# A change to a kernel

A Trainium2 kernel in raw Bass. Each change is traced through the code before it is run; then its result is given, and at the end why.

## The inputs

From the reference program:

~~~python
D_MODEL = 1024
BATCH = 1
SEQ = 256
DEPTH = 2
GRID_W = 64
CTX_LEN = 256
EPS = 1e-6
ROPE_THETA = 10000.0
F32 = jnp.float32
A_HEADS = 4
A_QK_DIM = 64
A_V_DIM = 2 * A_QK_DIM
A_WIDTH = A_HEADS * A_V_DIM
A_PROJ = 2 * (A_HEADS * 2 * A_QK_DIM) + A_WIDTH
Q_BLOCK = 128
B_HEADS = 8
B_HEAD = 64
B_WIDTH = B_HEADS * B_HEAD
B_DECAY_LORA = 64
B_AAA_LORA = 64
B_GATE_LORA = 128
B_GN_EPS = 64e-5
B_PROJ = 3 * B_WIDTH + B_DECAY_LORA + B_AAA_LORA + B_GATE_LORA
C_HEADS = 8
C_HEAD = 64
C_WIDTH = C_HEADS * C_HEAD
C_GROUPS = 2
C_REP = C_HEADS // C_GROUPS
C_STATE = 128
C_CONV = 5
C_CHUNK = 128
C_CONV_DIM = C_WIDTH + 2 * C_GROUPS * C_STATE
C_PROJ = C_WIDTH + C_CONV_DIM + 2 * C_HEADS
D_HEADS = 4
D_KEY = 64
D_VAL = 128
D_WIDTH = D_HEADS * D_VAL
D_GATE_LORA = 16
D_GATE_TAU = 16.0
D_CHUNK = 64
D_PROJ = 2 * D_HEADS * D_KEY + 2 * D_WIDTH + D_GATE_LORA
MLP_HIDDEN = 4 * D_MODEL
EVEN_IN = A_PROJ + B_PROJ
ODD_IN = C_PROJ + D_PROJ
MIX_WIDTH = A_WIDTH + B_WIDTH
def setup_inputs(seed=0):
    out = dict(first_inputs(seed))
    for name, value in second_inputs(seed + 1).items():
        if name != "x":
            out[name + "_2"] = value
    return out
def setup_inputs(seed=0):
    import zlib
    import numpy as np
    out = dict(_drawn_inputs(seed))
    spreads = {}
    factors = {'l0_norm1': 3.296,
     'l0_lam_q1': 4.634,
     'l0_lam_q2': 64.0,
     'l0_lam_k2': 4.171,
     'l0_subln': 10.654,
     'l0_w2_f': 8.0,
     'l0_w2_b': 8.0,
     'l0_a0': 8.0,
     'l0_k_k': 10.434,
     'l0_k_a': 3.922,
     'l0_lnx_w': 7.284,
     'l0_lnx_b': 43.844,
     'l1_conv_b': 6.772,
     'l1_d_skip': 200.0,
     'l1_ssm_norm': 28.752,
     'l1_gk_b_f': 8.0,
     'l1_gk_b_b': 8.0,
     'l1_gla_norm': 43.996,
     'sink_2': 8.0,
     'l0_norm2': 3.631,
     'l1_norm2': 5.185,
     'l1_dt_bias_f': 26.616,
     'l1_dt_bias_b': 29.624,
     'l1_a_log_b': 26.816,
     'l1_a_log_f': 8.0}
    for name, (base, spread) in spreads.items():
        noise = np.random.default_rng([zlib.crc32(name.encode()), seed]).standard_normal(out[name].shape)
        drawn = base * np.exp(spread * noise) if base else spread * noise
        out[name] = __import__('jax').numpy.asarray(drawn.astype(out[name].dtype))
    for name, factor in factors.items():
        out[name] = (out[name] * factor).astype(out[name].dtype)
    return out
~~~

## The kernel

This version passes the check below. Parts that the changes do not touch are left out, as marked.

~~~python
from contextlib import ExitStack
import numpy as np
import concourse.bass as bass
from concourse import mybir
F32 = mybir.dt.float32
F32R = mybir.dt.float32r
I32 = mybir.dt.int32
ALU = mybir.AluOpType
ACT = mybir.ActivationFunctionType
LOG_EXP = "natural_log_exp_and_others"
AX_X = mybir.AxisListType.X
P = 128
D = 1024
KT = D // P
LAT = 256
TOK = 512
CH = 128
NCH = TOK // CH
HID = 4096
FF = 2816
SLOTS = 4
SW = 256
EPS = 1e-6
# ... lines 24 to 26 left out
C_IDENT, C_ONES, C_BLK, C_LE, C_GE = (P * n for n in range(5))
# ... lines 28 to 31 left out
HALF = 64
# ... lines 33 to 136 left out
        self.net, self.nc, self.name, self.sems = net, net.nc, name, []
    def sem(self, what):
        s = self.nc.alloc_semaphore(f"{self.name}_{what}")
        self.sems.append(s)
        return s
# ... lines 142 to 155 left out
        self.net.cleared = self.sems
class Chain:
    def __init__(self, engine, sem):
        self.engine, self.sem, self.n = engine, sem, 0
    def __call__(self, step):
        self.n += 1
        step.then_inc(self.sem, 1)
        self.engine.wait_ge(self.sem, self.n)
    def later(self, step):
        self.n += 1
        step.then_inc(self.sem, 1)
        return self.n
    def until(self, n):
        self.engine.wait_ge(self.sem, n)
class Weights:
    def __init__(self, loops, tail, slot, kts=(KT,) * SLOTS, depth=1):
        self.loops, self.tail, self.slot, self.kts, self.depth = loops, tail, slot, kts, depth
# ... lines 173 to 176 left out
def columns(w, first, count):
    view = w[:, first:first + count].rearrange("(t k) (n m) -> n k t m", k=P, m=SW)
    return Weights(count // SW // SLOTS, count // SW % SLOTS, lambda i, s: view[SLOTS * i + s])
def joined(a, b):
    n, count = SLOTS * a.loops + a.tail, SLOTS * (a.loops + b.loops) + a.tail + b.tail
    def slot(i, s):
# ... lines 183 to 193 left out
class Net:
# ... lines 195 to 205 left out
        self.PT = sb("PT", [P, 32, TOK])
# ... lines 207 to 223 left out
        self.SC = sb("SC", [P, 9240])
# ... lines 225 to 235 left out
    def const(self, at, width=P):
        return self.CONST[:, at:at + width]
# ... lines 238 to 252 left out
    def fetch(self, sync, w, i, s):
        view = self.RING[:, s, 0:w.kts[s] * SW].rearrange("p (t m) -> p t m", m=SW)
        sync.dma_start(view, w.slot(i, s)).then_inc(self.ring_loaded[s], 16)
    def spent(self, w):
        for s in range(SLOTS):
            self.ring_base[s] += 16 * (w.loops + (s < w.tail))
def feed(net, sp, w, used, following, straight=False):
# ... lines 260 to 283 left out
def three_passes(net, bank, s, m, kt, x, at, n, start, stop):
    high, low = net.high(s, m)[:, kt, :], net.low(s, kt, m)
    x_high, x_low = x.high[:, at, 0:n], x.low[:, at, 0:n]
    net.nc.tensor.matmul(bank[:, 0:n], high, x_high, start=start, stop=False)
# ... lines 288 to 294 stand in the diff
                                                 for what in ("summed", "copied", "folded"))
        self.views = [net.ins[f"l{n}_mod_w"].rearrange("(t k) (n m) -> n k t m", k=P, m=SW) for n in range(2)]
        self.c = net.SC[:, 8440:8696].rearrange("p (t m) -> p t m", m=32)
        self.rows = net.SC[:, 8700:8956]
        self.sums = net.ps[7][:, 0:SW]
        self.columns = net.ps[7][:, 256:512].rearrange("p (t n) -> p t n", n=2)
        self.base = list(net.ring_base)
    def spent(self, first, last):
        for n in range(first, last + 1):
            self.net.ring_base[n % SLOTS] += 16
    def resume(self, first):
        self.base = [self.net.ring_base[s] - 16 * (first // SLOTS) for s in range(SLOTS)]
    def fetch(self, sp, n):
        s, half = n % SLOTS, self.ALL // 2
        view = self.net.RING[:, s, :].rearrange("p (t m) -> p t m", m=SW)
        sp.dma_start(view, self.views[n // half][n % half]).then_inc(self.net.ring_loaded[s], 16)
# ... lines 311 to 321 left out
    def copy(self, act, n):
        act.wait_ge(self.summed, n + 1)
        if n:
            act.wait_ge(self.folded, n)
        act.activation(self.rows, self.sums, ACT.Copy).then_inc(self.copied, 1)
    def fold(self, pe, n, first):
        pe.wait_ge(self.copied, n + 1)
# ... lines 329 to 331 left out
        last.then_inc(self.folded, 1)
    def bias(self, dve, stage, first, last):
        stage_first, stage_last = stage
        dve.wait_ge(self.folded, stage_last + 1)
        count, layer, of = 2 * (last + 1 - first), 2 * first // 48, 2 * (first - stage_first)
        at = COL[f"l{layer}_mod_b"] + 2 * first - 48 * layer
        return self.nc.vector.tensor_tensor(self.net.MOD[:, 2 * first:2 * last + 2, :], self.columns[:, of:of + count, :],
                                            self.net.PAR[:, at:at + count].unsqueeze(2).to_broadcast([P, count, 2]),
                                            ALU.add)
    def gain(self, layer, half):
        net, gain, at = self.net, COL[f"l{layer}_norm{half + 1}"], 48 * layer + 24 * half + 8
# ... lines 343 to 346 left out
    def __init__(self, net, st, name, w, x, before=None, parted=False, banks=8):
        self.net, self.w, self.x, self.before, self.parted, self.banks = net, w, x, before, parted, banks
# ... lines 349 to 368 left out
        net, s = self.net, q % SLOTS
# ... lines 370 to 379 left out
        net, s = self.net, q % SLOTS
# ... lines 381 to 392 left out
    def passes(self, q, m, kt, tokens, start=None, stop=None):
        net, s, depth, bank = self.net, q % SLOTS, self.w.depth, self.bank(q, m, tokens)
# ... lines 395 to 402 left out
    def half(self, pe, q, m, tokens, wait=None):
        self.ready(pe, q, m)
        for kt in range(self.w.kts[q % SLOTS]):
# ... lines 406 to 409 left out
class Lead:
    TOKENS = (slice(0, LAT), slice(LAT, TOK))
    def __init__(self, net, st, layer, half):
        self.net, self.layer, self.half = net, layer, half
        name = f"lead{layer}{half}"
        self.lat_done, self.squared, self.summed, self.rstd_ready, self.scaled, self.high_ready, self.split_ready = (
            st.sem(f"{name}_{what}") for what in ("lat_done", "squared", "summed", "rstd_ready", "scaled",
                                                  "high_ready", "split_ready"))
# ... lines 418 to 440 left out
    def roots_and_highs(self, act, between=None):
        net, link = self.net, Chain(act, self.act_own)
        for j, tokens in enumerate(self.TOKENS):
# ... lines 444 to 446 left out
            for t in range(KT):
                act.wait_ge(self.scaled, KT * j + t + 1)
                act.activation(net.OR[:, t, tokens], net.HT[:, t, tokens], ACT.Identity,
                               bias=self.shift(t, j)).then_inc(self.high_ready, 1)
# ... lines 451 to 455 left out
        net, tokens = self.net, self.TOKENS[j]
# ... lines 457 to 460 left out
        net, tokens = self.net, self.TOKENS[j]
# ... lines 462 to 476 left out
    HT, PT, OT = net.HT[:, :, :], net.PT[:, :, :], net.OT[:, :, :]
# ... lines 478 to 669 left out
class OddInputs:
    def __init__(self, net, st, odd):
        self.net, self.odd, self.ssd, self.gla = net, odd, SsdMemory(net), GlaMemory(net)
# ... lines 673 to 686 left out
        self.bias = lambda d, t: net.par("l1_gk_b_f" if d == 0 else "l1_gk_b_b", t)
# ... lines 688 to 693 left out
        net, nc, ssd = self.net, self.net.nc, self.ssd
# ... lines 695 to 725 left out
    def logs(self, act, d):
        gate = self.gla.cum[:, d].rearrange("p t c m -> p t (c m)")
        for t in range(2):
            act.wait_ge(self.gate_raw, 2 * d + t + 1)
            act.activation(gate[:, t, :], self.gate_bank(t), ACT.Abs, bias=self.bias(d, t)).then_inc(self.gate_abs, 1)
        act.wait_ge(self.gate_abs, 2 * d + 2)
        self.chain(act.activation(gate, gate, ACT.Exp, scale=-1.0))
        act.activation(gate, gate, ACT.Ln, bias=1.0).then_inc(self.log_ready, 1)
    def on_act(self, act, q):
        net, ssd = self.net, self.ssd
# ... lines 736 to 758 left out
    def convolve(self, dve, link, t):
        net, width = self.net, self.ssd.widths[t]
        slot, half = (2, t - 6) if t >= 6 else (4 + t // 2, t % 2)
# ... lines 762 to 764 left out
        dve.wait_ge(self.odd.taken, 2 * slot + half + 1)
        link(dve.tensor_scalar(acc, x, tap(2), None, ALU.mult))
        for k in (0, 1, 3, 4):
            o = k - 2
            to, of = slice(max(0, -o), LAT - max(0, o)), slice(max(0, o), LAT - max(0, -o))
# ... lines 770 to 779 left out
    def sum_logs(self, dve, link, d):
# ... lines 781 to 783 left out
        for t in range(2):
            for c in range(NCH):
                into, of = cum[:, t, c, :], low[:, t, CH * c:CH * c + CH]
                if d:
                    into, of = into[:, ::-1], of[:, ::-1]
# ... lines 789 to 791 left out
        net, ssd = self.net, self.ssd
# ... lines 793 to 838 left out
class Renewal:
    def __init__(self, net, st, name, y_gains, gains, y=None):
        self.net, self.y, self.y_gains, self.gains = net, y, y_gains, gains
# ... lines 842 to 851 left out
    def add_first_squares(self, pool, link, part):
        of = self.y or self.x
# ... lines 854 to 864 left out
    def square_last(self, act, n, of):
        act.activation(self.last_squares[n], of, ACT.Square).then_inc(self.last_square, 1)
# ... lines 867 to 882 left out
    def renew(self, dve, link, between={}):
        vector, x, y = self.net.nc.vector, self.x, self.y
        dve.wait_ge(self.root_ready, 1)
        def scale(t):
            into = y[t] if y else x[t]
            step = vector.scalar_tensor_tensor(into, into, self.y_gains[t], self.r1, ALU.mult, ALU.mult)
            return link.later(step) if y else step.then_inc(self.renewed, 1)
# ... lines 890 to 927 left out
class Recall:
    def __init__(self, net, st):
        self.net = net
        (self.rows_in, self.turned, self.copied, self.squared, self.summed_up, self.summed, self.root_ready) = (
            st.sem(f"memory_{what}") for what in ("rows_in", "turned", "copied", "squared", "summed_up", "summed",
                                                  "root_ready"))
        self.rows = net.XT[:, :, LAT:TOK]
# ... lines 935 to 940 left out
    def turn(self, pe, f):
        if f == 0:
            pe.wait_ge(self.rows_in, 32)
        if f >= 2:
            pe.wait_ge(self.copied, f - 1)
# ... lines 946 to 950 left out
    def copy(self, act, f):
        act.wait_ge(self.turned, f + 1)
        act.activation(self.raw[:, f, :], self.net.ps[6 + f % 2][:, 0:LAT], ACT.Copy).then_inc(self.copied, 1)
    def square(self, act, f):
        if f == 0:
            act.wait_ge(self.turned, KT)
            act.wait_ge(self.copied, KT)
# ... lines 958 to 966 left out
    def sum_up(self, pe):
        pe.wait_ge(self.summed_up, 1)
        pe.wait_ge(self.copied, KT)
# ... lines 970 to 972 left out
        into = SecondMemory(self.net).memory_root
        act.wait_ge(self.summed, 1)
        link(act.activation(into, self.net.ps[7][:, 0:LAT], ACT.Ln, scale=1.0 / D, bias=self.net.eps(EPS)))
        act.activation(into, into, ACT.Exp, scale=-0.5).then_inc(self.root_ready, 1)
class RecallSplit:
    def __init__(self, net, st, layer):
        self.net, self.mem = net, SecondMemory(net)
# ... lines 980 to 991 left out
        super().__init__(net, st, name, w, x, before, banks=6)
# ... lines 993 to 1018 left out
        net = self.net
# ... lines 1020 to 1026 left out
    for n, kt in enumerate(order):
# ... lines 1028 to 1037 left out
    into = net.XT[:, tile, 0:LAT]
# ... lines 1039 to 1055 left out
    HT, PT, OT = net.HT[:, :, :], net.PT[:, :, :], net.OT[:, :, :]
# ... lines 1057 to 1226 left out
class LatentLead:
    def __init__(self, net, st, layer, half):
        self.net, self.layer, self.half = net, layer, half
# ... lines 1230 to 1265 left out
    def highs(self, act, between={}):
        for t in range(KT):
            act.wait_ge(self.scaled, t + 1)
            act.activation(self.net.OR[:, t, 0:LAT], self.net.HT[:, t, 0:LAT], ACT.Identity,
                           bias=self.shift(t)).then_inc(self.high_ready, 1)
# ... lines 1271 to 1273 left out
        net, vector = self.net, self.net.nc.vector
# ... lines 1275 to 1286 left out
class SecondMixers:
    def __init__(self, net, st, layer, squares):
        self.net, self.nc, self.mem, self.layer, self.squares = net, net.nc, SecondMemory(net), layer, squares
        mem = self.mem
        self.heads = []
# ... lines 1292 to 1302 left out
        sem = lambda what: st.sem(f"mixers_{what}")
# ... lines 1304 to 1330 left out
    def on_pe(self, pe):
        net, nc, mem = self.net, self.nc, self.mem
# ... lines 1333 to 1375 left out
        def weigh(pair):
            pe.wait_ge(self.shares_copied, pair + 1)
            for u, _ in halves(pair):
                self.wait_copy(pe, u)
            for kt in range(2):
                for u, rows in halves(pair):
                    last = nc.tensor.matmul(self.out_bank(u)[rows, 0:LAT], self.heads[u][2][:, kt, :],
                                            mem.prob_t[:, u % 4, LAT * kt:LAT * kt + LAT], start=(kt == 0), stop=(kt == 1))
            last.then_inc(self.out_ready, 1)
# ... lines 1385 to 1423 left out
    def on_act(self, act, between={}):
        net, mem = self.net, self.mem
        def exps(u):
            act.wait_ge(self.max_ready, u + 1)
            for t in range(2):
                prob = mem.prob[:, u % 4, t, :]
                of, by = ((prob, 1.0) if self.has_sink(u) else
# ... lines 1431 to 1433 left out
            if self.has_sink(u):
                act.activation(mem.stat[:, u, 4:6], mem.stat[:, u, 0:2], ACT.Exp,
                               bias=self.heads[u][3]).then_inc(self.exp_ready, 1)
        def copy(u):
            act.wait_ge(self.turned, u + 1)
            if u >= 4:
                act.wait_ge(self.out_ready, u // 2 - 1)
            act.activation(mem.prob_t[:, u % 4, :], self.turned_bank(u)[:, :], ACT.Copy).then_inc(self.copied_by_act, 1)
# ... lines 1442 to 1486 left out
    def on_dve(self, dve, link):
        net, nc, mem = self.net, self.nc, self.mem
# ... lines 1489 to 1525 left out
        def copy(u):
            dve.wait_ge(self.turned, u + 1)
            if u >= 4:
                dve.wait_ge(self.out_ready, u // 2 - 1)
            nc.vector.tensor_copy(mem.prob_t[:, u % 4, :], self.turned_bank(u)[:, :]).then_inc(self.copied_by_dve, 1)
# ... lines 1531 to 1559 left out
def second_layer_stage(net, layer, w_out, w_ffn_in, w_ffn_out, w_in, following):
    nc, mem = net.nc, SecondMemory(net)
    PT, OT = net.PT[:, :, :], net.OT[:, :, :]
# ... lines 1563 to 1565 left out
    last = layer == 1
# ... lines 1567 to 1571 left out
    with Stage(net, f"second_layer{layer}") as st:
# ... lines 1573 to 1592 left out
        turned, copied, stored = st.sem("turned"), [st.sem(f"copied{a}") for a in range(2)], st.sem("stored")
        at_gates, at_down = out.total, out.total + gates.total
        at_in = at_down + down.total
        rows = PT[:, 16:20, :].rearrange("p t m -> p (t m)").rearrange("p (a d) -> p a d", a=2)
        @st.sync
        def _(sp):
            for n, part in enumerate(run):
                part.fetch_all(sp, run[n + 1].w if n + 1 < len(run) else following)
            if last:
                for n in range(4):
                    a, at = n % 2, 512 * (n // 2)
                    sp.wait_ge(copied[a], n // 2 + 1)
# ... lines 1605 to 1660 left out
        def _(act):
            link = Chain(act, act_own)
            load_log_exp(net, act)
            def root(g):
                act.wait_ge(group_summed, g + 1)
                link(act.activation(group_roots[g], group_banks[g], ACT.Ln, scale=1.0 / (P * len(groups[g])),
                                    bias=net.eps(EPS)))
# ... lines 1668 to 1715 left out
            if last:
                for n in range(2):
                    act.wait_ge(turned, 2 * n + 2)
                    act.activation(rows[:, 1, 512 * n:512 * n + 512], net.ps[1 + 2 * n][:, :],
                                   ACT.Copy).then_inc(copied[1], 1)
        @st.vector
        def _(dve):
# ... lines 1723 to 1774 left out
            if last:
                for n in range(2):
                    dve.wait_ge(turned, 2 * n + 1)
                    nc.vector.tensor_copy(rows[:, 0, 512 * n:512 * n + 512], net.ps[2 * n][:, :]).then_inc(copied[0], 1)
def first_stage(net, mod, w_in):
    nc, ins, n_first = net.nc, net.ins, mod.FIRST
    rows = net.PT[:, 31, 0:3 * P].rearrange("p (g m) -> p g m", m=P)
    tokens = net.PT[:, 0:2 * NCH, :].rearrange("p t m -> p (t m)").rearrange("p (t d) -> p t d", d=D)
    square, rstd = net.PT[:, 8:10, :].rearrange("p t m -> p (t m)"), net.PT[:, 30, :]
    sums, roots = net.SC[:, 8960:8964], net.SC[:, 8964:8968]
    mod_rows = [mod.rows, net.SC[:, 8968:9224]]
    spread, sections = net.ps[6][:, :], net.ps[6][:, 0:4 * n_first].rearrange("p (k n) -> p k n", n=2)
    slots = [n for p in range(n_first // 2) for n in (p, n_first // 2 + p)]
    landing = [net.PT[:, 16 + 4 * n:20 + 4 * n, :].rearrange("p t m -> p (t m)") for n in range(3)]
    HT, HR, OR = net.HT[:, :, :], net.HR[:, :, :], net.OR[:, :, :]
# ... lines 1790 to 1795 stand in the diff
        x_in, slot_in = [st.sem(f"x{t}_in") for t in range(NCH)], [st.sem(f"slot{n}_in") for n in range(3)]
        rows_in = [st.sem(f"rows{g}_in") for g in range(2)]
# ... lines 1798 to 1803 stand in the diff
            st.sem("shifted_by_dve"), st.sem("shifted_by_act"), st.sem("high_ready"), st.sem("split_ready"))
        lam_exp, lam_sums, own, act_own = st.sem("lam_exp"), st.sem("lam_sums"), st.sem("dve_own"), st.sem("act_own")
# ... lines 1806 to 1811 left out
        def fetch_rows(queue, some):
            for g, r, name, count in some:
# ... lines 1814 to 1820 left out
        def _(sp):
# ... lines 1822 to 1825 left out
            for k, n in enumerate(slots):
                if k >= 3:
                    sp.wait_ge(mod.summed, k - 2)
                sp.dma_start(landing[k % 3].rearrange("p (t m) -> p t m", m=SW), mod.views[0][n]).then_inc(slot_in[k % 3], 16)
# ... lines 1830 to 1841 left out
        def _(pool):
# ... lines 1843 to 1854 left out
            pool.wait_ge(mod.summed, n_first)
            for into, of in small:
                pool.dma_start(into, of).then_inc(smalls_in, 16)
# ... lines 1858 to 1864 left out
        def _(pe):
            ident = net.const(C_IDENT)
            def add(k):
                pe.wait_ge(slot_in[k % 3], 16 * (k // 3 + 1))
                if k:
                    pe.wait_ge(mod.copied, k)
# ... lines 1871 to 1876 left out
            def fold(k):
                pe.wait_ge(mod.copied, k + 1)
# ... lines 1879 to 1883 left out
                last.then_inc(mod.folded, 1)
# ... lines 1885 to 1906 left out
            pe.wait_ge(copied, 2)
# ... lines 1908 to 1920 left out
            pe.wait_ge(copied, len(copies_by_dve))
# ... lines 1922 to 1952 left out
                    products(q, m, (4, 5))
# ... lines 1954 to 1962 stand in the diff
                    turn_rows(1, net.ps[6])
# ... lines 1964 to 1967 left out
        def _(act):
            link = Chain(act, act_own)
# ... lines 1970 to 1973 left out
            def copy(k):
                act.wait_ge(mod.summed, k + 1)
                if k > 1:
                    act.wait_ge(mod.folded, k - 1)
                act.activation(mod_rows[k % 2], mod.sums, ACT.Copy).then_inc(mod.copied, 1)
            def operand(p):
# ... lines 1980 to 1982 left out
                for j, at in parts:
                    h = HT[:, t, at:at + LAT]
                    act.activation(h, h, ACT.Identity, scale=net.AFF[:, 0, t, j:j + 1],
                                   bias=net.MOD[:, t, j:j + 1]).then_inc(shifted_by_act, 1)
# ... lines 1987 to 2007 left out
            copy(0)
            copy(1)
# ... lines 2010 to 2012 left out
            copy(2)
            part.high(act, 1, 0)
            copy(3)
            part.high(act, 1, 1)
            operand(1)
            copy(4)
            part.high(act, 2, 0)
            copy(5)
            part.high(act, 2, 1)
            operand(2)
            copy(6)
            copy(7)
            operand(3)
            highs(3)
            fetch_rows(act, places[n_now:])
# ... lines 2028 to 2033 stand in the diff
                if q == 6:
# ... lines 2035 to 2037 left out
        def _(dve):
            link = Chain(dve, own)
# ... lines 2040 to 2047 left out
            def modulate(p):
                dve.wait_ge(mod.folded, 2 * p + 2)
# ... lines 2050 to 2070 left out
            def norm(t):
                if t in copies_by_act:
                    dve.wait_ge(copied_by_act, copies_by_act.index(t) + 1)
# ... lines 2074 to 2079 stand in the diff
            dve.wait_ge(rstd_ready, 1)
            norm(0)
# ... lines 2082 to 2103 left out
            nc.vector.tensor_scalar(net.DER[:, 28:32], k_a, -1.0, 1.0, ALU.mult, ALU.add)
            nc.vector.tensor_scalar(net.DER[:, 32:33], net.par("l0_subln"), 1.0 - LAM_INIT, None, ALU.mult)
# ... lines 2106 to 2111 stand in the diff
                    for h in range(2):
# ... lines 2113 to 2116 left out
                elif q == 7:
                    dve.wait_ge(lam_exp, 1)
                    link(nc.vector.tensor_tensor(net.LAM[:, 0:1], net.LAM[:, 3:4], net.LAM[:, 2:3], ALU.subtract))
# ... lines 2120 to 2125 stand in the diff
    part = net.SC[:, 2048:2048 + 2 * LAT].rearrange("p (b m) -> p b m", m=LAT)
    with Stage(net, "diff_prepare") as st:
# ... lines 2128 to 2134 stand in the diff
            for t in range(8):
# ... lines 2136 to 2139 left out
            for t in range(NCH):
# ... lines 2141 to 2145 left out
        def _(act):
            for t in range(NCH):
# ... lines 2148 to 2150 left out
        def _(dve):
            link = Chain(dve, own)
# ... lines 2153 to 2160 left out
def diff_attention_stage(net, mod, first_slot, last_slot):
    nc = net.nc
    near = [net.HT[:, t, :] for t in range(KT)] + [net.PT[:, t, :] for t in range(26, 32)]
    values = net.SC[:, 0:2048].rearrange("p (t m) -> p t m", m=512)
    prob = net.SC[:, 2048:4096].rearrange("p (b m k) -> p b m k", b=2, m=2)
    mixed = net.SC[:, 4096:5120].rearrange("p (b k) -> p b k", b=2)
    mixed_t = net.SC[:, 5120:6144].rearrange("p (b k) -> p b k", b=2)
    stat = net.SC[:, 6144:6144 + 8 * 16].rearrange("p (u n) -> p u n", n=8)
    units = [(h, q) for h in range(4) for q in range(NCH)]
    first_key = lambda q: 0 if q < 2 else 2
    scale = 64 ** -0.5
    with Stage(net, "diff_attention") as st:
        scored, max_ready, exp_ready = st.sem("scored"), st.sem("max_ready"), st.sem("exp_ready")
        mixed_ready, turned, turned_copied = st.sem("mixed_ready"), st.sem("turned"), st.sem("turned_copied")
# ... lines 2175 to 2181 stand in the diff
            for n in range(first_slot + SLOTS, last_slot + SLOTS + 1):
# ... lines 2183 to 2185 left out
        def _(pool):
            by_part = lambda v: v.rearrange("p (s m) -> p s m", m=LAT)
            for t, sums in enumerate(near):
                of, into = by_part(net.PT[:, 12 + t, :]), by_part(sums)
                pool.tensor_tensor(into[:, :, 1:LAT - 1], of[:, :, 0:LAT - 2], of[:, :, 2:LAT],
                                   ALU.add).then_inc(near_ready, 1)
                pool.tensor_copy(into[:, :, 0:1], of[:, :, 1:2]).then_inc(near_ready, 1)
                pool.tensor_copy(into[:, :, LAT - 1:LAT], of[:, :, LAT - 2:LAT - 1]).then_inc(near_ready, 1)
        @st.tensor
        def _(pe):
            def score(u):
                h, q = units[u]
# ... lines 2198 to 2205 left out
            def weigh(u):
                h, q = units[u]
                pe.wait_ge(turned_copied, u + 1)
                if q == 0 and h:
                    pe.wait_ge(out_taken, h)
                for t in range(first_key(q), NCH):
                    last = nc.tensor.matmul(net.ps[6][:, P * q:P * q + P], values[:, t, P * h:P * h + P],
                                            mixed_t[:, u % 2, P * t:P * t + P],
                                            start=(t == first_key(q)), stop=(t == NCH - 1))
                last.then_inc(out_ready, 1)
# ... lines 2216 to 2236 left out
        def _(act):
            def exps(u):
# ... lines 2239 to 2242 left out
                for m in range(2):
                    act.activation(prob[:, u % 2, m, k0:TOK], net.ps[2 * (u % 2) + m][:, k0:TOK], ACT.Exp,
                                   bias=stat[:, u, m:m + 1], scale=scale,
# ... lines 2246 to 2270 left out
        def _(dve):
# ... lines 2272 to 2285 left out
            for u, (h, q) in enumerate(units):
# ... lines 2287 to 2290 left out
                link(nc.vector.tensor_scalar(prob[:, u % 2, 1, k0:TOK], prob[:, u % 2, 1, k0:TOK],
# ... lines 2292 to 2294 left out
                nc.vector.scalar_tensor_tensor(mixed[:, u % 2, k0:TOK], prob[:, u % 2, 0, k0:TOK], stat[:, u, 4:5],
                                               prob[:, u % 2, 1, k0:TOK], ALU.mult, ALU.add).then_inc(mixed_ready, 1)
                if u + 2 < len(units):
# ... lines 2298 to 2302 left out
                    dve.wait_ge(out_ready, 4 * h)
                    nc.vector.tensor_copy(net.OT[:, h - 1, :], net.ps[6][:, :]).then_inc(out_taken, 1)
# ... lines 2305 to 2312 stand in the diff
        net.log_exp_loaded = True
def inverse_roots(net, act, own, ready, steps):
    load_log_exp(net, act)
    for n, (sem, value, into, of, scale, eps) in enumerate(steps):
        act.wait_ge(sem, value)
        step = act.activation(into, of, ACT.Ln, scale=scale, bias=eps)
# ... lines 2319 to 2322 left out
    for _, _, into, _, _, _ in steps:
        act.activation(into, into, ACT.Exp, scale=-0.5).then_inc(ready, 1)
def group_norm_stage(net, name, groups, n, eps, adds=(), mod=None, slot=None):
    nc = net.nc
    with Stage(net, name) as st:
        squared, summed, rstd_ready = st.sem("squared"), st.sem("summed"), st.sem("rstd_ready")
        own, act_own = st.sem("dve_own"), st.sem("act_own")
        steps = [t for g in groups for t in zip(g[0], g[3])]
        if mod:
            @st.sync
            def _(sp):
                sp.wait_ge(mod.summed, slot + 1)
# ... lines 2335 to 2408 left out
def scan_decays(nc, mem, d, t):
    for c in range(NCH):
        into, of = mem.cum_pairs[:, t, c, :], mem.sig_pairs[:, t, c, :]
        if d:
            into, of = into[:, ::-1], of[:, ::-1]
        last = nc.vector.tensor_tensor_scan(into, mem.ones, of, 0.0, ALU.mult, ALU.add)
# ... lines 2415 to 2430 left out
        c, after = order[j], order[j + 1]
        step = nc.vector.tensor_tensor(mem.far[:, :, c], mem.far[:, :, c], mids[:, :, after, first], ALU.add)
    step.then_inc(carry_ready, 1)
def rwkv_prepare_stage(net, mod, first_slot, last_slot):
    nc, mem = net.nc, RwkvMemory(net)
    lora, gate = 24, 25
    rows = lambda v: v.rearrange("p c m -> p (c m)")
# ... lines 2438 to 2441 left out
    with Stage(net, "rwkv_prepare") as st:
# ... lines 2443 to 2446 left out
        summed, gated, cum_ready, exped, carry_ready = (st.sem("summed"), st.sem("gated"), st.sem("cum_ready"),
                                                        st.sem("exped"), st.sem("carry_ready"))
# ... lines 2449 to 2494 left out
        def _(act):
# ... lines 2496 to 2501 left out
            def gates(some):
                for t in some:
                    act.wait_ge(summed, t + 1)
                    act.activation(rows(mem.sig[:, t]), decay_in[t], ACT.Sigmoid,
                                   bias=net.par("l0_w0_f", t)).then_inc(gated, 1)
# ... lines 2507 to 2510 left out
            for t in range(4):
                act.wait_ge(a_summed, t + 1)
                act.activation(b[t], a_in[t], ACT.Sigmoid, bias=net.par("l0_a0", t)).then_inc(a_ready, 1)
            act.activation(net.PT[:, gate, :], net.PT[:, gate, :], ACT.Sigmoid)
            for n in range(first_slot, first_slot + 2):
                mod.copy(act, n)
            inverse_roots(net, act, link, root_ready, [(floor_ready, t + 1, norm[:, t, :], norm[:, t, :], 1.0, 0.0)
                                                       for t in range(4)])
            mod.copy(act, first_slot + 2)
            kr = mem.kr.rearrange("p t c n m -> p (t c) n m")
# ... lines 2521 to 2526 stand in the diff
            act.activation(mem.near, mem.near, ACT.Exp, scale=-DECAY)
            act.activation(mem.far, mem.far, ACT.Exp, scale=-DECAY)
# ... lines 2529 to 2537 stand in the diff
            for t in range(4):
# ... lines 2539 to 2563 left out
def rwkv_back_decay_stage(net, mod, first_slot, last_slot):
    nc, mem = net.nc, RwkvMemory(net)
    with Stage(net, "rwkv_back_decay") as st:
        summed, gated, cum_ready, exped, own = (st.sem("summed"), st.sem("gated"), st.sem("cum_ready"),
                                                st.sem("exped"), st.sem("dve_own"))
# ... lines 2569 to 2584 left out
        def _(act):
            net.log_exp_loaded = False
            for t in range(4):
                act.wait_ge(summed, t + 1)
                act.activation(mem.sig[:, t].rearrange("p c m -> p (c m)"), net.ps[t][:, :], ACT.Sigmoid,
                               bias=net.par("l0_w0_b", t)).then_inc(gated, 1)
# ... lines 2591 to 2620 left out
def rwkv_chunks_stage(net, d):
# ... lines 2622 to 2629 left out
    heads = [(t, o) for t in range(4) for o in range(2)]
    LV = range(1, N_LEVELS + 1)
    slot = lambda q, t: slice(256 * q + HALF * t, 256 * q + HALF * t + HALF)
# ... lines 2633 to 2637 left out
    with Stage(net, f"rwkv_chunks{d}") as st:
# ... lines 2639 to 2778 left out
        def _(act):
            for n, cp in enumerate(pairs):
                for b, (bank, of) in enumerate(((net.ps[6], mem.btok), (net.ps[7], mem.ktok))):
                    act.wait_ge(tok_turned, 2 * n + b + 1)
                    copy_tokens(act, of, bank, cp, b == 1).then_inc(tok_copied, 1)
# ... lines 2784 to 2853 left out
def rwkv_finish_stage(net, mod, first_slot, last_slot, following):
# ... lines 2855 to 2862 left out
    with Stage(net, "rwkv_finish") as st:
# ... lines 2864 to 2870 left out
        def _(sp):
# ... lines 2872 to 2874 left out
            for s in sorted(range(following.first()), key=lambda s: s in taken):
                if s in taken:
                    sp.wait_ge(mod.summed, first_slot + taken.index(s) + 1)
# ... lines 2878 to 2936 left out
def odd_projection(w):
    starts = [0, 256, 512, 768, 1024, 1280, 1552, 1808, 2064, 2320, 2576, 2832]
    views = [w[:, c:c + SW].rearrange("(t k) m -> k t m", k=P) for c in starts]
# ... lines 2940 to 2982 left out
def odd_scan_stage(net):
    nc, mem, gla = net.nc, SsdMemory(net), GlaMemory(net)
    heads = lambda v: v.rearrange("p (h m) -> p h m", m=64)
# ... lines 2986 to 2996 left out
    with Stage(net, "odd_scan") as st:
# ... lines 2998 to 3128 left out
        def _(act):
            load_log_exp(net, act)
            def tokens(some):
                for n in some:
                    what, c, bank = turns[n]
                    of = net.ps[bank][:, :]
# ... lines 3135 to 3138 left out
                    else:
                        into, of = gla.vtok[c], of.rearrange("p (t m) -> p t m", m=LAT)
                    act.wait_ge(turned, n + 1)
                    act.activation(into, of, ACT.Copy).then_inc(tokens_ready, 1)
# ... lines 3143 to 3188 left out
        def _(dve):
            link = Chain(dve, own)
            clamp = GLA_CLAMP / tau
            def weigh(c):
                dve.wait_ge(cb_ready, c + 1)
                if c:
                    dve.wait_ge(att_ready, 4)
                for d, tri in enumerate((C_LE, C_GE)):
                    for g in range(2):
                        step = nc.vector.tensor_tensor(mem.cb[:, d, g, :], net.ps[2 + c][:, P * g:P * g + P],
                                                       net.const(tri), ALU.mult)
                step.then_inc(cb_masked, 1)
                dve.wait_ge(exp_ready, c + 1)
                dve.wait_ge(cb_masked, c + 1)
                for g in range(2):
                    for d in range(2):
                        four = mem.att[c][:, 8 * d + 4 * g:8 * d + 4 * g + 4, :]
                        nc.vector.tensor_tensor(four, four, mem.cb[:, d, g, :].unsqueeze(1).to_broadcast([P, 4, P]),
                                                ALU.mult).then_inc(att_ready, 1)
# ... lines 3208 to 3292 left out
def gla_scan_stage(net, following):
# ... lines 3294 to 3297 left out
    units = [(d, c) for d in range(2) for c in range(2)]
# ... lines 3299 to 3307 left out
        rows_turned, gated, squared, summed, act_own, root_ready = (
            st.sem("ssd_rows_turned"), st.sem("ssd_gated"), st.sem("ssd_squared"), st.sem("ssd_summed"),
            st.sem("act_own"), st.sem("ssd_root_ready"))
# ... lines 3311 to 3496 left out
class SecondMemory:
    def __init__(self, net):
# ... lines 3499 to 3511 left out
        self.memory, self.memory_root = net.HT[:, :, LAT:TOK], net.SC[:, 8868:9124]
def swiglu_weights(w):
    gate, up = (w[:, o:o + FF].rearrange("(t k) (n m) -> n k t m", k=P, m=SW) for o in (0, FF))
    pairs = FF // SW
    return Weights(pairs // 2, 2 * (pairs % 2), lambda i, s: (up if s % 2 else gate)[2 * i + s // 2])
def program(nc, ins, out):
    with ExitStack() as ctx:
        net = Net(nc, ctx, ins, out)
        both, lat = (lambda i, s: TOK), (lambda i, s: LAT)
        w_in0 = columns(ins["l0_w_in"], 0, 3328)
        w_in1, in1_order, in1_widths = odd_projection(ins["l1_w_in"])
        w_out = [columns(ins[f"l{n}_w_out"], 0, D) for n in range(2)]
        half = HID // 2
        w_up0 = [columns(ins["l0_mlp_w1"], half * n, half) for n in range(2)]
        w_down0 = [deep(ins["l0_mlp_w2"][half * n:half * n + half, :], (8, 8)) for n in range(2)]
        w_up1, w_down1 = columns(ins["l1_mlp_w1"], 0, HID), deep(ins["l1_mlp_w2"], (8, 8, 8, 8))
        w_in2 = [joined(columns(ins["w_mem_kv_2"][n], 0, 512), columns(ins["w_in_2"][n], 0, 1280)) for n in range(2)]
        w_out2 = [columns(ins["w_out_2"][n], 0, D) for n in range(2)]
        w_ffn_in = [swiglu_weights(ins["w_ffn_in_2"][n]) for n in range(2)]
        w_ffn_out = [deep(ins["w_ffn_out_2"][n], (6, 6, 5, 5)) for n in range(2)]
# ... lines 3532 to 3549 stand in the diff
        second_mlp_stage(net, w_out[1], w_up1, w_down1, w_in2[0], w_out2[0])
# ... lines 3551 to 3553 left out
def kernel(**inputs):
# ... lines 3555 to 3559 left out
    ins = {name: nc.dram_tensor(f"in_{name}", a.shape, mybir.dt.from_np(a.dtype), kind="ExternalInput").ap()
# ... lines 3561 to 3565 left out
~~~

## The check

Each version is built for the chip and then run in the instruction-level simulator with its race detector on. The run must end, and the outputs must be finite and agree with the reference within bounds. A version can fail by a data race, a semaphore race, a deadlock, NaN or inf, wrong values, a read of memory that it has not written, or a refusal by the build. The simulator fills memory that was never written with NaN and refuses most reads of bytes that still belong to an earlier tile.

## Change 1, to the kernel above

~~~diff
--- before.py
+++ after.py
@@ -288,7 +288,7 @@
     net.nc.tensor.matmul(bank[:, 0:n], high, x_low, start=False, stop=False)
     return net.nc.tensor.matmul(bank[:, 0:n], low, x_high, start=False, stop=stop)
 class Modulation:
-    FIRST, ALL = 8, 48
+    FIRST, HOSTED, ALL = 8, 16, 48
     def __init__(self, net, ctx):
         self.net, self.nc = net, net.nc
         self.summed, self.copied, self.folded = (ctx.enter_context(net.nc.semaphore(f"mod_{what}"))
@@ -1790,6 +1790,10 @@
     parts = ((0, 0), (1, LAT))
     everything = slice(0, TOK)
     by_pairs = 3
+    late = range(n_first, mod.HOSTED)
+    late_landing = [net.PT[:, 26 - 4 * n:30 - 4 * n, :].rearrange("p t m -> p (t m)") for n in range(2)]
+    sums_by_place = [(mod.rows, net.SC[:, 8968:9224]), (net.PT[:, 30, 0:SW], net.PT[:, 30, SW:2 * SW])]
+    fetched_at, weighed_at, added_at = 2, 3, 5
     turn_order, copies_by_dve, copies_by_act = [7, 6, 0, 3, 1, 4, 2, 5], [7, 6, 0, 1, 2], [3, 4, 5]
     with Stage(net, "first") as st:
         const_in, c_in, late_in = st.sem("const_in"), st.sem("c_in"), st.sem("late_in")
@@ -1798,6 +1802,7 @@
         zeroed, c_turned, c_ready, turned = st.sem("zeroed"), st.sem("c_turned"), st.sem("c_ready"), st.sem("turned")
         copied, copied_by_act = st.sem("copied"), st.sem("copied_by_act")
         rows_turned, cols_ready = st.sem("rows_turned"), st.sem("cols_ready")
+        late_slot_in, weighing = [st.sem(f"late_slot{n}_in") for n in range(2)], st.sem("weighing")
         root_ready, root_spread, rstd_ready, normed, aff_ready = (st.sem("root_ready"), st.sem("root_spread"),
                                                                   st.sem("rstd_ready"), st.sem("normed"), st.sem("aff_ready"))
         shifted_by_dve, shifted_by_act, high_ready, split_ready = (
@@ -1954,9 +1959,20 @@
             for q in range(by_pairs):
                 for m in range(2):
                     products(q, m, (6, 7))
+            def add_places(n):
+                pe.wait_ge(mod.summed, n + 1)
+                pe.wait_ge(mod.copied, n + 1)
+                for m in range(2):
+                    for j in range(2):
+                        last = nc.tensor.matmul(mod.columns[:, 2 * (n - n_first) + m, j:j + 1],
+                                                sums_by_place[n % 2][j][:, P * m:P * m + P], net.const(C_ONES, 1),
+                                                start=True, stop=True)
+                last.then_inc(mod.folded, 1)
             for q in range(by_pairs, part.total):
                 for m in range(2):
                     part.half(pe, q, m, everything)
+                if q - added_at + n_first in late:
+                    add_places(q - added_at + n_first)
                 if q == 8:
                     pe.wait_ge(aff_ready, KT // 2)
                     pe.wait_ge(rows_in[1], 16 * n_late_rows)
@@ -2028,6 +2044,13 @@
             for q in range(part.total):
                 if q >= 2:
                     highs(q + 2)
+                n = q - fetched_at + n_first
+                if n in late:
+                    act.wait_ge(*((mod.copied, n - 1) if n >= n_first + 2 else (mod.summed, n_first)))
+                    act.dma_start(late_landing[n % 2].rearrange("p (t m) -> p t m", m=SW),
+                                  mod.views[0][n]).then_inc(late_slot_in[n % 2], 16)
+                if q == 11:
+                    act.wait_ge(mod.copied, mod.HOSTED)
                 for m in range(2):
                     act.wait_ge(part.used, 2 * q + m + 1)
                     act.activation(net.PT[:, 2 * q + m, :], part.bank(q, m)[:, :], ACT.Copy).then_inc(part.taken, 1)
@@ -2074,6 +2097,24 @@
                 else:
                     dve.wait_ge(copied, copies_by_dve.index(t) + 1)
                 nc.vector.tensor_tensor(HT[:, t, :], net.XT[:, t, :], rstd, ALU.mult).then_inc(normed, 1)
+            weighed = Chain(dve, weighing)
+            def weigh(n):
+                dve.wait_ge(late_slot_in[n % 2], 16 * ((n - n_first) // 2 + 1))
+                if n >= n_first + 2:
+                    dve.wait_ge(mod.folded, n - 1)
+                for kt in range(KT):
+                    of = late_landing[n % 2][:, SW * kt:SW * kt + SW]
+                    for j in range(2):
+                        into, c = sums_by_place[n % 2][j], mod.c[:, kt, j:j + 1]
+                        if kt:
+                            weighed.until(weighed.n - 1)
+                            step = nc.vector.scalar_tensor_tensor(into, of, c, into, ALU.mult, ALU.add)
+                        else:
+                            step = nc.vector.tensor_scalar(into, of, c, None, ALU.mult)
+                        if kt < KT - 1:
+                            weighed.later(step)
+                        else:
+                            step.then_inc((mod.summed, mod.copied)[j], 1)
             for f in copies_by_dve:
                 dve.wait_ge(turned, turn_order.index(f) + 1)
                 nc.vector.tensor_copy(net.XT[:, f, :], net.ps[f][:, :]).then_inc(copied, 1)
@@ -2106,6 +2147,8 @@
             for q in range(part.total):
                 if q >= 2:
                     lows(q + 2)
+                if q - weighed_at + n_first in late:
+                    weigh(q - weighed_at + n_first)
                 if q == 5:
                     dve.wait_ge(smalls_in, 16 * (6 + 5 + 1 + 4 + 8))
                     skip = net.HEADROW[:, 32:40].rearrange("p (t h) -> p t h", h=2)
@@ -2120,6 +2163,7 @@
                     link(nc.vector.tensor_scalar(net.LAM[:, 0:1], net.LAM[:, 0:1], LAM_INIT, None, ALU.subtract))
                 elif q in (8, 9):
                     take_rows(q - 7, net.ps[6])
+            mod.bias(dve, (n_first, mod.HOSTED - 1), n_first, mod.HOSTED - 1)
 def diff_prepare_stage(net, mod):
     nc = net.nc
     values = net.SC[:, 0:2048].rearrange("p (t m) -> p t m", m=512)
@@ -2128,7 +2172,7 @@
         rotated, added, turned, own = st.sem("rotated"), st.sem("added"), st.sem("turned"), st.sem("dve_own")
         @st.sync
         def _(sp):
-            for n in range(mod.FIRST, mod.FIRST + SLOTS):
+            for n in range(mod.HOSTED, mod.HOSTED + SLOTS):
                 mod.fetch(sp, n)
         @st.tensor
         def _(pe):
@@ -2175,7 +2219,7 @@
         out_ready, out_taken, own = st.sem("out_ready"), st.sem("out_taken"), st.sem("dve_own")
         near_ready, damped = st.sem("near_ready"), st.sem("damped")
         ahead = range(first_slot, first_slot + 3)
-        upto = [first_slot + 3 + u + 3 * u // 16 for u in range(len(units) + 1)]
+        upto = [first_slot + 3 + (last_slot - first_slot - 2) * u // 16 for u in range(len(units) + 1)]
         hosted = [range(upto[u], upto[u + 1]) for u in range(len(units))]
         @st.sync
         def _(sp):
@@ -2305,8 +2349,8 @@
             shift(len(near) - 1)
             dve.wait_ge(out_ready, len(units))
             nc.vector.tensor_copy(net.OT[:, 3, :], net.ps[6][:, :])
-            mod.bias(dve, (first_slot, last_slot), first_slot, 23)
-            mod.bias(dve, (first_slot, last_slot), 24, last_slot)
+            for some in ((first_slot, 23), (24, last_slot)):
+                mod.bias(dve, (first_slot, last_slot), *some)
 def load_log_exp(net, act):
     if not net.log_exp_loaded:
         act.preload_act_table_set(LOG_EXP)
@@ -2521,6 +2565,7 @@
             act.wait_ge(cum_ready, 1)
             act.activation(kr[:, :, 1, :], flat(mem.cum), ACT.Exp, scale=-DECAY).then_inc(exped, 1)
             act.activation(flat(mem.bd), flat(mem.cum), ACT.Exp, scale=DECAY).then_inc(exped, 1)
+            mod.copy(act, first_slot + 3)
             act.wait_ge(cum_ready, 2)
             act.activation(kr[:, :, 0, :], flat(mem.sig), ACT.Exp, scale=-DECAY).then_inc(exped, 1)
             act.wait_ge(carry_ready, 1)
@@ -2529,9 +2574,8 @@
             for c in range(NCH):
                 act.wait_ge(turned, c + 1)
                 copy_tokens(act, mem.vtok, net.ps[(4, 5, 0, 2)[c]], c, True)
-                mod.copy(act, first_slot + 3 + c)
-            for n in range(first_slot + 3 + NCH, last_slot + 1):
-                mod.copy(act, n)
+                if first_slot + 4 + c <= last_slot:
+                    mod.copy(act, first_slot + 4 + c)
         @st.vector
         def _(dve):
             link = Chain(dve, own)
@@ -3532,18 +3576,18 @@
         HT, HR, OR = net.HT[:, :, :], net.HR[:, :, :], net.OR[:, :, :]
         mod = Modulation(net, ctx)
         first_stage(net, mod, w_in0)
-        mod.resume(mod.FIRST)
+        mod.resume(mod.HOSTED)
         diff_prepare_stage(net, mod)
-        diff_attention_stage(net, mod, 8, 29)
+        diff_attention_stage(net, mod, 16, 33)
         heads = [net.OT[:, h, :] for h in range(4)]
         group_norm_stage(net, "diff_norm", [([o], [o], [net.DER[:, 32:33]], [net.PT[:, h, :]])
-                                            for h, o in enumerate(heads)], TOK, 1e-5, mod=mod, slot=30)
-        rwkv_prepare_stage(net, mod, 31, 38)
+                                            for h, o in enumerate(heads)], TOK, 1e-5, mod=mod, slot=34)
+        rwkv_prepare_stage(net, mod, 35, 40)
         rwkv_chunks_stage(net, 0)
-        rwkv_back_decay_stage(net, mod, 39, 43)
+        rwkv_back_decay_stage(net, mod, 41, 43)
         rwkv_chunks_stage(net, 1)
         rwkv_finish_stage(net, mod, 44, 47, w_out[0])
-        mod.spent(mod.FIRST, mod.ALL - 1)
+        mod.spent(mod.HOSTED, mod.ALL - 1)
         first_mlp_stage(net, w_out[0], w_up0, w_down0, w_in1, in1_order, in1_widths)
         odd_scan_stage(net)
         gla_scan_stage(net, w_out[1])
~~~

### Trace

1. The diff, hunk by hunk.
 - `Modulation`: `HOSTED = 16` is added.
 - `first_stage` setup: late pieces 8..15, two landings in PT, two pairs of sum places, and offsets 2, 3, 5.
 - New semaphores `late_slot_in[2]` and `weighing`.
 - PE: `add_places(n)` writes `mod.columns` (bank 7) and increments `mod.folded`.
 - ACT: late DMAs, and a wait at q == 11.
 - DVE: `weigh(n)` increments `mod.summed` and `mod.copied`; a closing `mod.bias` is added.
 - `diff_prepare`: fetches start at 16.
 - `diff_attention`: `upto` is generalised; the bias calls become a loop.
 - `rwkv_prepare`: the copies are respread.
 - `program`: slot ranges are renumbered.

2. Landings. `26 - 4*n : 30 - 4*n` gives PT 26..29 for even n and 22..25 for odd n. Sum places are SC 8700:8956 with SC 8968:9224 (even), and PT 30 in halves (odd). A landing holds 4*512 = 2048 = KT*SW floats, so the shape fits. The old landings are PT 16..27, used for slots k = 0..7 with n_first 8, so late landing 0 overlaps old landing 2 (24..27), and late landing 1 overlaps old landings 1 and 2.

3. Does the first late DMA overwrite an old landing still being read? For n = 8 and 9 ACT waits `mod.summed >= n_first`, which is 8, so all eight first pieces were summed on PE. PT 28..29 belonged to no old landing. PT 30 was `rstd` and PT 31 was `rows`; both lie outside the landings.

4. Is PT 30 free when `weigh(9)` writes it? `rstd` is read by the `norm(t)` calls on DVE, and those stand before the q loop on the same engine. The writes come from `weigh` at q = 4. DVE reaches that write only behind waits on ACT work that had itself waited for `normed`, which each `norm(t)` increments. The writer of `rstd` was waited on through `rstd_ready`. Closed.

5. The projection also writes PT: `net.PT[:, 2 * q + m, :]`. w_in0 has 3328 columns, so 13 blocks of 256, q = 0..12, PT 0..25. Late landing 1, PT 22..25, is therefore written at q = 11 and 12. Landing 0, PT 26..29, is never written there. ACT waits `mod.copied >= mod.HOSTED` (16) at q == 11 before the copies into PT 22 and 23. `copied` reaches 16 at the last step of `weigh(15)` for j = 1. Its j = 0 last step was issued before that and reads the same landing; the DVE queue is strict FIFO and j = 0 completes first. Closed for the landing.

6. Schedule. Fetch n at q = n - 8 + 2: n = 8 at q 2, n = 15 at q 9. Weigh at q = n - 5: 3..10. Add at q = n - 3: 5..12. `part.total` is 13, so add of 15 falls at q = 12, inside the loop, and `by_pairs` 3 starts it at q = 3. All eight are reached.

7. Does ACT at q = 11 deadlock? It waits for DVE's `weigh(15)` at DVE iteration 10. `weigh(15)` waits `mod.folded >= 14`, given by `add_places(13)` at PE q = 10. PE q = 10 needs banks freed by ACT's copies (eight banks in pairs, perhaps fewer), up to about q = 6..9, before ACT reaches q = 11. It also needs highs and lows of operands, but those cover only KT = 8 plus ring splits `highs(q + 2)` and `lows(q + 2)`. PE q = 10 needs highs(10) at ACT q = 8 and lows(10) at DVE q = 8. Both precede. Closed.

8. ACT fetch of n = 10 at q = 4 waits `copied >= 9`: after `weigh(8)` at DVE q = 3. That needs the DMA issued at ACT q = 2. DVE q = 3 `lows(5)` depends on ACT `highs(5)` at q = 3, before the wait at q = 4. For n = 15 at ACT q = 9, `copied >= 14` needs `weigh(13)` at DVE q = 8, which needs `folded >= 12` from `add_places(11)` at PE q = 8; highs(8) came at ACT q = 6. At PE q == 8 the row turn follows and waits on `aff_ready` and `rows_in[1]`, after add. No cycle shows.

9. Is the `mod.summed` count safe with two incrementers? PE gives the first 8, DVE the next. DVE's first `weigh(8)` increment comes at q = 3, and `modulate(p)` on DVE waited `folded >= 8` earlier, following all summed and copied increments. So `summed` is 8 before DVE adds. Waits for 8 remain monotone, with GPSIMD's `wait_ge(mod.summed, n_first)` possibly being met later at a higher value. ACT's waits for 8 likewise. Could the checker refuse a semaphore incremented by two engines? The increments are ordered through `folded`, so each value has one meaning.

10. `mod.folded >= n-1` in `weigh(10)` needs 9: the fold of n = 8 finished, freeing even places. For n = 8 and 9 the places were `mod.rows` and the second row, last read by PE folds of the first eight; DVE waited for `folded` 8 in `modulate(3)`. Is `net.SC[:, 8968:9224]` also otherwise used? It was `mod_rows[1]`, same lifetime. `roots` end at 8968, no overlap.

11. Chain in `weigh`. For kt = 0, `later` gives steps 1 (j 0) and 2 (j 1). At kt = 1, j = 0, `until(weighed.n - 1)` = 1: the j = 0 step. At j = 1, n = 3, until 2: the j = 1 step. At kt = 7, j = 0: n = 14, until 13, which is kt 6 j 0. Its step increments `summed` and does not advance n, so at j = 1 `weighed.n` is still 14 and `until(13)` waits only for kt 6 j 0, whereas `into` of j = 1 was written by step 14. Is step 14 then unordered?

12. Step 14 (kt 6, j 1) writes place 1; the kt 7 j 1 step reads place 1. Between them stands the kt 7 j 0 instruction, with no wait on step 14 itself. The Trainium skill says the DRAIN does not make a same-engine read-after-write safe without a semaphore, though one intervening DVE op removed the staleness in measurement. The kernel waits for such dependencies throughout, and the race detector orders by semaphores: `weighed.until(weighed.n - 1)` waits for 13 where 14 is needed. For 256 elements the read begins with nothing that orders it after step 14's completion.

13. Does anything else order it? The kt 7 j 0 instruction also waited only for 13, and its own completion is not waited on. The next `until` comes in `weigh(n + 1)`. The following `weigh`'s kt = 1 values start with n = 16, until 15, correct; each `weigh` repeats the flaw at kt = 7. No line closes it.

14. The PE side waits `summed >= n+1` and `copied >= n+1`, ordered. `mod.columns` uses bank 7, columns 256..511, `2*(n-8)+m` = 0..15 in pairs of 32 columns; `start=True, stop=True` with nothing accumulating, so cleared bits do no harm. Whether bank 7 is used by `part.bank` depends on lines left out.

15. Remaining renumbering: attention 16..33 hosts 16 over units, with `upto` running 19..35 in its formula: 33 - 16 - 2 = 15, ending 19 + 15 = 34. Norm 34, prepare 35..40, back 41..43, finish 44..47: contiguous. Prepare copies 35, 36, 37, 38, then 39, 40. `mod.bias(16, 23)` and `(24, 33)` fit; the closing bias covers 8..15.

16. Ranking: the missed wait at kt 7, j = 1 is met on every schedule, in `first_stage`, ahead of anything downstream. The values might still come out right in a FIFO engine, but the access pair is unordered under semaphores. The forecast is a data race on `sums_by_place[0][1]` in `weigh(8)`; the residual doubt is whether the detector treats one intervening DVE instruction as ordering.

Verdict before the run: it fails with a data race (chance of passing: 14 in 100).

### Result

The version failed with a data race.

~~~text
RaceCondition: Single-core race (core 0)
READ(SC_69) without proper synchronization with prior op WRITE(SC_69) which is DVE instruction #72, but this READ is only synchronized with DVE instructions through #71.
Prior Instruction I-1465 : DVE TensorScalarPtr wait:S[first_weighing]>=12 out=[dt.float32@SC_69_set+8968:[[9240, 128], [1, 256]]] in=[dt.float32@PT_51_set+14848:[[16384, 128], [1, 256]], dt.float32@SC_69_set+8633:[[9240, 128], [1, 1]], dt.float32@SC_69_set+8968:[[9240, 128], [1, 256]]] op0=AluOpType.mult reverse0=False op1=AluOpType.add reverse1=False apply_transpose=False is_tensor_scalar_addr=False is_scalar_tensor_tensor=True is_tensor_tensor_scan=False negate_second_output=False  update:S[first_weighing]++1
Current Instruction I-1469 : DVE TensorScalarPtr wait:S[first_weighing]>=13 out=[dt.float32@SC_69_set+8968:[[9240, 128], [1, 256]]] in=[dt.float32@PT_51_set+15104:[[16384, 128], [1, 256]], dt.float32@SC_69_set+8665:[[9240, 128], [1, 1]], dt.float32@SC_69_set+8968:[[9240, 128], [1, 256]]] op0=AluOpType.mult reverse0=False op1=AluOpType.add reverse1=False apply_transpose=False is_tensor_scalar_addr=False is_scalar_tensor_tensor=True is_tensor_tensor_scan=False negate_second_output=False  update:S[mod_copied]++1
~~~

## Trying a fix

Steps 11 and 12 found this fault: I-1469 is the kt 7, j 1 step, waiting for `first_weighing` 13, while I-1465, its kt 6 predecessor, is step 14. The last pair needs `weighed.n - 1 + j`, because its j = 0 step counts on `mod.summed`.

~~~diff
--- before.py
+++ after.py
@@ -2108,5 +2108,5 @@
                         into, c = sums_by_place[n % 2][j], mod.c[:, kt, j:j + 1]
                         if kt:
-                            weighed.until(weighed.n - 1)
+                            weighed.until(weighed.n - 1 if kt < KT - 1 else weighed.n - 1 + j)
                             step = nc.vector.scalar_tensor_tensor(into, of, c, into, ALU.mult, ALU.add)
                         else:
~~~

Each accumulation now waits for the step that last wrote its own place: in `weigh(8)` the last pair waits for 13 and 14, in `weigh(9)` for 27 and 28. Both counts come from earlier DVE instructions, so no new deadlock arises. No increment moves. The residual risk is a second fault behind this one, chiefly in the use of bank 7 or the renumbered slots, whose left-out lines cannot be checked. Chance of passing: 83 in 100.

The patched version passed the check.

The pass confirms the count: at `kt = 7` each step now waits for its own predecessor. The patch cures the fault and adds no wait beyond the one missing; late fetching, weighing and renumbered slots all stay. The pass also answers the forecast's doubt about bank 7 and the slots, for the simulator only, since the patched version was not run on a chip. The other hunks were tested only together.

## Why change 1 failed

The rule, from the message, is that a read must be synchronized with the DVE write itself, not just with the step before it. Before the change, this `weigh(n)` of `first_stage` and its chain did not exist, so these sums had no such wait to keep.

Chip harm is not settled. The Trainium skill's VectorE page says a same-engine read-after-write is unsafe without a wait, yet one intervening DVE op removed the staleness measured. Here one intervenes.

The trace in hindsight. The forecast was right, and steps 11 and 12 decided it.

False: step 15, "hosts 16 over units" and "`upto` running 19..35". The formula gives 19 + 15 * u // 16, so 19..34; it hosts 15 pieces, 19 to 33, over 16 units, after the three in `ahead`. The same step's "ending 19 + 15 = 34" already contradicts the range.

False too: step 10, "For n = 8 and 9 the places were `mod.rows` and the second row". That holds for n = 8 alone; the places of n = 9 are the two halves of PT 30, as steps 2 and 4 have it.

Step 7's bank reuse ("about q = 6..9") is a guess, step 9 rests on `modulate` calls that are left out, step 4 on `norm` calls of which only `norm(0)` is printed, and step 14 leaves bank 7 open. The patched version leaves those places alone, and its pass shows that they hide no fault that the simulator finds; it does not show what the left-out lines say.

To carry over. When a chained loop interleaves two accumulators and its last steps signal another semaphore than the chain's own, recount each wait for those last steps: a wait written relative to the chain's counter stops advancing there.
